# A change to a kernel

A Trainium2 kernel in Tile. Each change is traced through the code before it is run; then its result is given, and at the end why.

## The inputs

From the reference program:

~~~python
D_MODEL = 1024
BATCH = 1
SEQ = 512
DEPTH = 2
CONV_WIDTH = 31
RET_HEADS = 4
RET_QK_DIM = D_MODEL
RET_V_DIM = 2 * D_MODEL
RET_HEAD_QK = RET_QK_DIM // RET_HEADS
RET_HEAD_V = RET_V_DIM // RET_HEADS
RET_CHUNK = 128
ROPE_BASE = 10000.0
FFN_DIM = 2816
FFN_CONV_WIDTH = 3
N_MIXERS = 2
N_CONV_LAYERS = (DEPTH + 1) // 2
N_RET_LAYERS = DEPTH // 2
EPS = 1e-6
kernel_name = "hybrid_conformer_conv_retnet_convffn"
_drawn_inputs = setup_inputs
def setup_inputs(seed: int = 0) -> dict:
    key = jax.random.key(seed)
    ks = jax.random.split(key, 20)
    D, F = D_MODEL, FFN_DIM
    na, nb = N_CONV_LAYERS, N_RET_LAYERS
    def nrm(k, shape, scale):
        return jax.random.normal(k, shape, dtype=jnp.float32) * scale
    ret_in = 2 * RET_QK_DIM + 2 * RET_V_DIM
    return {
        "x": nrm(ks[0], (BATCH, SEQ, D), 1.0),
        "positions": jnp.broadcast_to(jnp.arange(SEQ, dtype=jnp.int32)[None, :], (BATCH, SEQ)),
        "conv_w_in": nrm(ks[1], (na, D, 2 * D), D ** -0.5),
        "conv_dw_w": nrm(ks[2], (na, CONV_WIDTH, D), CONV_WIDTH ** -0.5),
        "conv_dw_b": nrm(ks[3], (na, D), 0.01),
        "conv_ln_g": 1.0 + nrm(ks[4], (na, D), 0.01),
        "conv_ln_b": nrm(ks[5], (na, D), 0.01),
        "conv_w_out": nrm(ks[6], (na, D, D), D ** -0.5),
        "ret_w_in": nrm(ks[7], (nb, D, ret_in), D ** -0.5),
        "ret_gn_g": 1.0 + nrm(ks[8], (nb, RET_V_DIM), 0.01),
        "ret_w_out": nrm(ks[9], (nb, RET_V_DIM, D), RET_V_DIM ** -0.5),
        "ffn_w_in": nrm(ks[10], (DEPTH, D, 2 * F), D ** -0.5),
        "ffn_dw_w": nrm(ks[11], (DEPTH, FFN_CONV_WIDTH, F), FFN_CONV_WIDTH ** -0.5),
        "ffn_dw_b": nrm(ks[12], (DEPTH, F), 0.01),
        "ffn_w_out": nrm(ks[13], (DEPTH, F, D), F ** -0.5),
        "norm_mix_g": 1.0 + nrm(ks[14], (DEPTH, D), 0.01),
        "norm_ffn_g": 1.0 + nrm(ks[15], (DEPTH, D), 0.01),
        "final_g": 1.0 + nrm(ks[16], (D,), 0.01),
    }
def setup_inputs(seed=0):
    import zlib
    import numpy as np
    out = dict(_drawn_inputs(seed))
    spreads = {}
    factors = {'conv_dw_b': 3.586,
     'conv_ln_g': 6.156,
     'conv_ln_b': 6.655,
     'ret_gn_g': 8.0,
     'ffn_dw_b': 7.971,
     'norm_mix_g': 4.522,
     'norm_ffn_g': 5.243,
     'final_g': 5.711}
    for name, (base, spread) in spreads.items():
        noise = np.random.default_rng([zlib.crc32(name.encode()), seed]).standard_normal(out[name].shape)
        drawn = base * np.exp(spread * noise) if base else spread * noise
        out[name] = __import__('jax').numpy.asarray(drawn.astype(out[name].dtype))
    for name, factor in factors.items():
        out[name] = (out[name] * factor).astype(out[name].dtype)
    return out
~~~

## The kernel

This version passes the check below. Lines that stand in the diff are not repeated here, as marked.

~~~python
from contextlib import ExitStack
import numpy as np
import concourse.bass as bass
import concourse.tile as tile
from concourse import mybir
from concourse._compat import with_exitstack
F32 = mybir.dt.float32
F32R = mybir.dt.float32r
I32 = mybir.dt.int32
AF = mybir.ActivationFunctionType
ALU = mybir.AluOpType
PSUM = bass.MemoryType.PSUM
P = 128
D = 1024
S = 512
KD = D // P
NTB = S // P
CW = 31
H = 4
DK = 256
DV = 512
F = 2816
# ... lines 23 to 30 stand in the diff
    v = 0x28BE60DB9391054A7F09D5F47D4D377036D8A5664F10E4107F9458EAF7AEF158
    parts, shift = [], 256
    for i in range(4):
        w = (v >> (shift - 18 - 16 * i)) & (0x3FFFF if i == 0 else 0xFFFF)
        parts.append(float(w) * 2.0 ** (-18 - 16 * i))
    return parts
@with_exitstack
def trunk(ctx, tc, x, positions, conv_w_in, conv_dw_w, conv_dw_b, conv_ln_g, conv_ln_b, conv_w_out,
          ret_w_in, ret_gn_g, ret_w_out, ffn_w_in, ffn_dw_w, ffn_dw_b, ffn_w_out,
          norm_mix_g, norm_ffn_g, final_g, ident_d, decay_d, invf_d, out):
    nc = tc.nc
    pe, act, dve, pool = nc.tensor, nc.scalar, nc.vector, nc.gpsimd
    cp = ctx.enter_context(tc.tile_pool(name="cp", bufs=1))
    wp = ctx.enter_context(tc.tile_pool(name="wp", bufs=1))
    xp = ctx.enter_context(tc.tile_pool(name="xp", bufs=1))
    sp = ctx.enter_context(tc.tile_pool(name="sp", bufs=4))
    pp = ctx.enter_context(tc.tile_pool(name="pp", bufs=8, space=PSUM))
    def psum(name):
        return pp.tile([P, S], F32, tag="ps", name=name)
    descs = []
    def cols(w, r0, nk, c0, ncol):
        descs.append((w[r0:r0 + nk * P, c0:c0 + ncol].rearrange("(k p) c -> p k c", p=P), nk, ncol))
    for c in range(4):
        cols(conv_w_in[0], 0, 8, 256 * c, 256)
        cols(conv_w_in[0], 0, 8, D + 256 * c, 256)
    for g in range(2):
        for kc in range(2):
            cols(conv_w_out[0], 512 * kc, 4, 512 * g, 512)
    def ffn_descs(l):
        for f0, f1 in HALVES:
            for f in range(f0, f1, 2):
                cols(ffn_w_in[l], 0, 8, f * P, 256)
                cols(ffn_w_in[l], 0, 8, F + f * P, 256)
            for g in range(2):
                for f in range(f0, f1, 4):
                    cols(ffn_w_out[l], f * P, min(4, f1 - f), 512 * g, 512)
    ffn_descs(0)
    def qk_descs(h):
        for part in range(2):
            cols(ret_w_in[0], 0, 8, D * part + DK * h, DK)
    def vg_descs(h, part):
        for kc in range(2):
            cols(ret_w_in[0], 512 * kc, 4, 2 * D + 2 * D * part + DV * h, DV)
    def ro_descs(h):
        for g in range(2):
            cols(ret_w_out[0], DV * h, 4, 512 * g, 512)
# ... lines 77 to 85 stand in the diff
    ffn_descs(1)
    state = {"emitted": 0, "used": 0}
    ready = {}
    def emit_weights(i):
        src, nk, ncol = descs[i]
        n = nk * ncol
        raw = wp.tile([P, 2048], F32, tag="wr", bufs=3, name=f"wr{i}")
        rv = raw[:, :n].rearrange("p (k c) -> p k c", k=nk)
        nc.sync.dma_start(rv, src)
        per = 1024 // ncol
        his, los = [], []
        for s in range(0, n, 1024):
            hi = wp.tile([P, 1024], F32R, tag="wh", bufs=4, name=f"wh{i}_{s}")
            lo = wp.tile([P, 1024], F32R, tag="wl", bufs=4, name=f"wl{i}_{s}")
            act.copy(hi, raw[:, s:s + 1024])
            dve.tensor_tensor(out=lo, in0=raw[:, s:s + 1024], in1=hi.bitcast(F32), op=ALU.subtract)
            his.append(hi)
            los.append(lo)
        def at(k, c0, c1):
# ... lines 105 to 115 stand in the diff
        pe.matmul(ps, wh, xh, start=first, stop=False)
        pe.matmul(ps, wl, xh, start=False, stop=False)
        pe.matmul(ps, wh, xl, start=False, stop=last)
    ident = cp.tile([P, P], F32, name="ident")
    act.dma_start(ident, ident_d)
    ones = cp.tile([P, P], F32, name="ones")
    pool.memset(ones, 1.0)
    def row_params(name, srcs):
        n = sum(s.shape[0] for s in srcs)
        dst = cp.tile([P, n], F32, name=name)
        r = sp.tile([P, P], F32, tag="rows", bufs=2, name=name + "r")
        o = 0
        for s in srcs:
            act.dma_start(r[o:o + s.shape[0], :], s)
            o += s.shape[0]
        ps = psum(name + "p")
        pe.transpose(ps[:, :n], r[:n, :], ident[:n, :n])
        act.copy(dst, ps[:, :n])
        return dst
    def rows(ap):
        return ap.rearrange("(r p) -> r p", p=P)
    gains = row_params("gains", [rows(norm_mix_g[0]), rows(norm_mix_g[1]), rows(norm_ffn_g[0]), rows(norm_ffn_g[1]),
                                 rows(conv_dw_b[0]), rows(conv_ln_g[0]), rows(conv_ln_b[0])])
    mix_g = [gains[:, 0:8], gains[:, 8:16]]
    ffn_g = [gains[:, 16:24], gains[:, 24:32]]
    dwb, lng, lnb = gains[:, 32:40], gains[:, 40:48], gains[:, 48:56]
    xT = [cp.tile([P, S], F32, name=f"xT{k}") for k in range(KD)]
    def rsqrt_small(v, n, name):
        t = sp.tile([P, 8], I32, tag="rq_i", name=name + "i")[:, :n]
        y = sp.tile([P, 8], F32, tag="rq_y", name=name + "y")[:, :n]
# ... lines 146 to 171 stand in the diff
        if gain is None:
            act.copy(hi, src)
            dve.tensor_tensor(out=lo, in0=src, in1=hi.bitcast(F32), op=ALU.subtract)
        else:
# ... lines 176 to 255 stand in the diff
        mean = cv.tile([P, S], F32, tag="mean", bufs=1, name="mean")
        act.activation(mean, pmean, AF.Copy, scale=1.0 / D)
# ... lines 258 to 313 stand in the diff
            act.activation(t, t, AF.Silu)
            pool.tensor_tensor(out=t, in0=t, in1=norm.rb, op=ALU.mult)
# ... lines 316 to 321 stand in the diff
    def rotary_tables(rp):
        posi = rp.tile([P, S], I32, tag="r0", name="posi")
        act.dma_start(posi, positions.partition_broadcast(P))
        invf = cp.tile([P, 1], F32, name="invf")
        act.dma_start(invf, invf_d)
        ang = rp.tile([P, S], F32, tag="r1", name="ang")
        pool.tensor_copy(ang, posi)
        pool.tensor_scalar(out=ang, in0=ang, scalar1=invf, scalar2=None, op0=ALU.mult)
        c = [rp.tile([P, S], F32, tag=f"rc{j}", name=f"rc{j}") for j in range(3)]
        dve.tensor_scalar(out=c[0].bitcast(I32), in0=ang.bitcast(I32), scalar1=-65536, scalar2=None, op0=ALU.bitwise_and)
        pool.tensor_tensor(out=ang, in0=ang, in1=c[0], op=ALU.subtract)
        dve.tensor_scalar(out=c[1].bitcast(I32), in0=ang.bitcast(I32), scalar1=-65536, scalar2=None, op0=ALU.bitwise_and)
        pool.tensor_tensor(out=c[2], in0=ang, in1=c[1], op=ALU.subtract)
        q = inv_two_pi_parts()
# ... lines 336 to 384 stand in the diff
                    dve.tensor_tensor(out=a, in0=ps[c], in1=cos, op=ALU.mult)
                    dve.tensor_tensor(out=b, in0=ps[1 - c], in1=sin, op=ALU.mult)
                    pool.tensor_tensor(out=a, in0=a, in1=b, op=ALU.add if c else ALU.subtract)
                    qk.append(split(a, f"qk{h}{part}{c}", ("qkh", "qkl"), rt6))
            return qk
        def ret_vg(h, part):
            res = []
            if part:
                gn = rt.tile([P, DV], F32, tag="gn", bufs=1, name=f"gn{h}")
                act.dma_start(gn, ret_gn_g[:, DV * h:DV * (h + 1)].partition_broadcast(P))
            ps = [psum(f"vg{h}{part}{tb}") for tb in range(NTB)]
            for kc in range(2):
                w = weights()
                for tb in range(NTB):
                    for k in range(4):
                        kk = 4 * kc + k
                        xh, xl = n2.xs[kk]
                        mm3(ps[tb], xh[:, tb * P:(tb + 1) * P], xl[:, tb * P:(tb + 1) * P], *w(k, 0, 512),
                            kk == 0, kk == KD - 1)
            for tb in range(NTB):
                rc = n2.r[:, tb:tb + 1]
                if part == 0:
                    res.append(split(ps[tb], f"v{h}{tb}", ("vh", "vl"), rt6, rc))
                else:
                    g = rt.tile([P, DV], F32, tag="gg", bufs=4, name=f"gg{h}{tb}")
                    act.activation(g, ps[tb], AF.Silu, scale=rc)
                    pool.tensor_tensor(out=g, in0=g, in1=gn, op=ALU.mult)
                    res.append(g)
            return res
        def ret_scores(h, qk):
            (q0, q1, k0, k1) = qk
            dm = rt.tile([P, S], F32, tag="dm", bufs=1, name=f"dm{h}")
            act.dma_start(dm, decay_d[h])
            sc = []
            for j in range(NTB):
                n = S - j * P
                ps = psum(f"sc{h}{j}")
                for d, (q, kk) in enumerate(((q0, k0), (q1, k1))):
                    sl = slice(j * P, (j + 1) * P)
                    mm3(ps[:, :n], kk[0][:, sl], kk[1][:, sl], q[0][:, j * P:], q[1][:, j * P:], d == 0, d == 1)
                t = rt.tile([P, S], F32, tag="sct", bufs=2, name=f"sct{h}{j}")
                dve.tensor_tensor(out=t[:, :n], in0=ps[:, :n], in1=dm[:, :n], op=ALU.mult)
                hi = rt.tile([P, n], F32R, tag=f"sch{j}", bufs=1, name=f"sch{h}{j}")
                lo = rt.tile([P, n], F32R, tag=f"scl{j}", bufs=1, name=f"scl{h}{j}")
                act.copy(hi, t[:, :n])
                dve.tensor_tensor(out=lo, in0=t[:, :n], in1=hi.bitcast(F32), op=ALU.subtract)
                sc.append((hi, lo))
            return sc
        def ret_o(h, sc, v, gg):
            mv = sp.tile([P, NTB, 2], F32, tag="mv", bufs=2, name=f"mv{h}")
            pso = []
            for i in range(NTB):
                ps = psum(f"o{h}{i}")
                for j in range(i + 1):
                    sl = slice((i - j) * P, (i - j + 1) * P)
                    mm3(ps, sc[j][0][:, sl], sc[j][1][:, sl], *v[j], j == 0, j == i)
                st = sp.tile([P, 6], F32, tag="bst", bufs=2, name=f"bst{h}{i}")
                dve.bn_stats(st, ps)
                dve.bn_aggr(mv[:, i, :], st)
                pso.append(ps)
            var = sp.tile([P, NTB], F32, tag="gvar", bufs=2, name=f"gvar{h}")
            dve.tensor_scalar(out=var, in0=mv[:, :, 1], scalar1=EPS, scalar2=None, op0=ALU.add)
            r = rsqrt_small(var, NTB, f"gr{h}")
            nb = sp.tile([P, NTB], F32, tag="gnb", bufs=2, name=f"gnb{h}")
            dve.scalar_tensor_tensor(out=nb, in0=mv[:, :, 0], scalar=-1.0, in1=r, op0=ALU.mult, op1=ALU.mult)
            for i in range(NTB):
                t = rt.tile([P, DV], F32, tag="sct", bufs=2, name=f"on{h}{i}")
                act.activation(t, pso[i], AF.Identity, scale=r[:, i:i + 1], bias=nb[:, i:i + 1])
                pool.tensor_tensor(out=gg[i], in0=gg[i], in1=t, op=ALU.mult)
        def ret_t(h, gg):
            ys = []
            for e in range(4):
                ps = psum(f"yt{h}{e}")
                for i in range(NTB):
                    pe.transpose(ps[:, i * P:(i + 1) * P], gg[i][:, e * P:(e + 1) * P], ident)
                ys.append(split(ps, f"yt{h}{e}", ("yth", "ytl"), rt4))
            return ys
        rt6 = es.enter_context(tc.tile_pool(name="rt6", reuse_waits="tile", bufs=4))
        rt4 = es.enter_context(tc.tile_pool(name="rt4", reuse_waits="tile", bufs=4))
        qk = ret_qk(0)
# ... lines 465 to 480 stand in the diff
        xt = [lp.tile([P, D], F32, name=f"xt{tb}") for tb in range(NTB)]
        fgb = lp.tile([P, D], F32, name="fgb")
# ... lines 483 to 489 stand in the diff
                        ps = psum(f"xo{tb}{kh}")
                        for k in range(4):
                            pe.transpose(ps[:, k * P:(k + 1) * P], xT[4 * kh + k][:, tb * P:(tb + 1) * P], ident)
                        act.copy(xt[tb][:, kh * 512:(kh + 1) * 512], ps)
            nk = len(ys)
            for g in range(2):
                ps = [psum(f"lo{n}{g}{tb}") for tb in range(NTB)]
                for k0 in range(0, nk, 4):
                    w = weights()
                    kn = min(4, nk - k0)
                    for tb in range(NTB):
                        for k in range(kn):
                            yh, yl = ys[k0 + k]
                            mm3(ps[tb], yh[:, tb * P:(tb + 1) * P], yl[:, tb * P:(tb + 1) * P], *w(k, 0, 512),
                                k0 + k == 0, k0 + k == nk - 1)
                for tb in range(NTB):
                    d = xt[tb][:, g * 512:(g + 1) * 512]
                    dve.tensor_tensor(out=d, in0=ps[tb], in1=d, op=ALU.add)
                    if n == 1 and g == 1:
                        for q in range(2):
                            j = xp.tile([P, S], F32, tag="nsq", bufs=2, name=f"junk{tb}{q}")
                            act.activation(j, xt[tb][:, q * 512:(q + 1) * 512], AF.Square, accum_out=ssq[:, tb, q:q + 1])
                        vv = sp.tile([P, 1], F32, tag="fv", name=f"fv{tb}")
                        dve.tensor_tensor(out=vv, in0=ssq[:, tb, 0:1], in1=ssq[:, tb, 1:2], op=ALU.add)
                        dve.tensor_scalar(out=vv, in0=vv, scalar1=1.0 / D, scalar2=EPS, op0=ALU.mult, op1=ALU.add)
                        r = rsqrt_small(vv, 1, f"fr{tb}")
                        dve.scalar_tensor_tensor(out=xt[tb], in0=xt[tb], scalar=r, in1=fgb, op0=ALU.mult, op1=ALU.mult)
                        nc.sync.dma_start(out[0, tb * P:(tb + 1) * P, :], xt[tb])
    assert state["used"] == len(descs)
_INS = ['x', 'positions', 'conv_w_in', 'conv_dw_w', 'conv_dw_b', 'conv_ln_g', 'conv_ln_b', 'conv_w_out',
        'ret_w_in', 'ret_gn_g', 'ret_w_out', 'ffn_w_in', 'ffn_dw_w', 'ffn_dw_b', 'ffn_w_out',
        'norm_mix_g', 'norm_ffn_g', 'final_g']
def _constants():
    ident = np.eye(P, dtype=np.float32)
    gamma = 1.0 - np.exp2(-5.0 - np.arange(H, dtype=np.float64))
    dist = np.arange(S)[None, :] - np.arange(P)[:, None]
    decay = np.where(dist[None] >= 0, gamma[:, None, None] ** np.maximum(dist, 0)[None], 0.0) * DK ** -0.5
    e = np.arange(0, DK, 2, dtype=np.float32) / np.float32(DK)
    invf = np.float32(1.0) / np.power(np.float64(10000.0), e.astype(np.float64)).astype(np.float32)
    return {"ident": ident, "decay": decay.astype(np.float32), "invf": invf.astype(np.float32).reshape(P, 1)}
def kernel(**inputs):
    import concourse.bacc as _bacc
    from concourse.bass_utils import run_bass_kernel_spmd as _run
    nc = _bacc.Bacc("TRN2", target_bir_lowering=False, num_devices=1)
    arrays, args = {}, []
    def give(name, a):
        a = np.ascontiguousarray(a)
        arrays[f"in_{name}_dram"] = a
        args.append(nc.dram_tensor(f"in_{name}_dram", a.shape, mybir.dt.from_np(a.dtype), kind="ExternalInput").ap())
    for name in _INS:
        give(name, inputs[name])
    for name, a in _constants().items():
        give(name, a)
    args.append(nc.dram_tensor("out_0_dram", (1, S, D), F32, kind="ExternalOutput").ap())
    with tile.TileContext(nc, schedule_with_timeline_sim=True) as tc:
        trunk(tc, *args)
    r = _run(nc, [arrays], core_ids=[0])
    return r.results[0]["out_0_dram"]
~~~

## The check

Each version is built for the chip and then run in the instruction-level simulator with its race detector on. The run must end, and the outputs must be finite and agree with the reference within bounds. A version can fail by a data race, a semaphore race, a deadlock, NaN or inf, wrong values, a read of memory that it has not written, or a refusal by the build. The simulator fills memory that was never written with NaN and refuses most reads of bytes that still belong to an earlier tile. Tile gives a tile its slot at its first write; tiles of one tag take their slots in the order in which the code first writes them, while other ready work may be reordered; a deadlock over slots is found when the kernel is built. The race detector takes semaphore waits and drains, with what follows from them, as order. Queue order serves between TensorE's matmuls and transposes, except in the row-tile case below; on another engine it does not order a compute instruction's write after an earlier compute instruction's read, whatever the distance. It also counts as data races, when nothing orders them, two engines on one PSUM bank and 32-partition quadrant, reads included; two matmuls from different row tiles of one tiling mode into one bank and quadrant; and two Pool instructions in which different Q7 cores both read or both write the same 16 partitions, the cores being counted from each operand's start partition. A wait on an engine's compute instruction covers its earlier compute instructions. Most reads of SBUF or PSUM bytes last written under another tensor's name are refused, padding included.

## Change 1, to the kernel above

~~~diff
--- before.py
+++ after.py
@@ -23,8 +23,8 @@
 NF = F // P
 EPS = 1e-6
 HALVES = [(0, 12), (12, 22)]
-N_PE = 4
-N_PL = 7
+N_PE = [0, 4, 4, 4, 4, 4, 8, 10]
+N_PL = [11, 11, 11, 11, 11, 11, 10, 8]
 MAGIC = 12582912.0
 TWO_PI = float(np.float32(6.283185))
 def inv_two_pi_parts():
@@ -77,9 +77,9 @@
     qk_descs(0)
     for h in range(H):
         vg_descs(h, 0)
+        vg_descs(h, 1)
         if h:
             ro_descs(h - 1)
-        vg_descs(h, 1)
         if h + 1 < H:
             qk_descs(h + 1)
     ro_descs(H - 1)
@@ -105,11 +105,13 @@
             o = (k % per) * ncol
             return his[k // per][:, o + c0:o + c1], los[k // per][:, o + c0:o + c1]
         ready[i] = at
+    def weights_ahead(n):
+        while state["emitted"] < min(state["used"] + n, len(descs)):
+            emit_weights(state["emitted"])
+            state["emitted"] += 1
     def weights(ahead=1):
         i = state["used"]
-        while state["emitted"] < min(i + 1 + ahead, len(descs)):
-            emit_weights(state["emitted"])
-            state["emitted"] += 1
+        weights_ahead(1 + ahead)
         state["used"] += 1
         return ready.pop(i)
     def mm3(ps, wh, wl, xh, xl, first, last):
@@ -146,26 +148,32 @@
         c = sp.tile([P, 8], F32, tag="rq_c", name=name + "c")[:, :n]
         dve.tensor_scalar(out=t, in0=v.bitcast(I32), scalar1=1, scalar2=None, op0=ALU.logical_shift_right)
         dve.tensor_scalar(out=y.bitcast(I32), in0=t, scalar1=-1.0, scalar2=float(0x5F3759DF), op0=ALU.mult, op1=ALU.add)
-        for _ in range(4):
+        for _ in range(3):
             dve.scalar_tensor_tensor(out=c, in0=y, scalar=-0.5, in1=y, op0=ALU.mult, op1=ALU.mult)
             dve.tensor_tensor(out=c, in0=c, in1=v, op=ALU.mult)
             dve.scalar_tensor_tensor(out=y, in0=c, scalar=1.5, in1=y, op0=ALU.add, op1=ALU.mult)
         return y
-    def rstd_from(acc, scale, name, bufs=2):
-        ps = psum(name + "s")
-        for tb in range(NTB):
-            pe.matmul(ps[:, tb:tb + 1], acc[:, tb * P:(tb + 1) * P], ones[:, 0:1], start=True, stop=True)
-        v = sp.tile([P, NTB], F32, tag="rs_v", name=name + "v")
-        dve.tensor_scalar(out=v, in0=ps[:, :NTB], scalar1=scale, scalar2=EPS, op0=ALU.mult, op1=ALU.add)
-        r = rsqrt_small(v, NTB, name)
-        pb = psum(name + "b")
-        for tb in range(NTB):
-            dg = sp.tile([P, P], F32, tag="diag", name=f"{name}d{tb}")
-            dve.tensor_scalar(out=dg, in0=ident, scalar1=r[:, tb:tb + 1], scalar2=None, op0=ALU.mult)
-            pe.matmul(pb[:, tb * P:(tb + 1) * P], ones, dg, start=True, stop=True)
-        rb = xp.tile([P, S], F32, tag="rbc", bufs=bufs, name=name + "r")
-        act.copy(rb, pb)
-        return r, rb
+    class Rstd:
+        def __init__(self, name):
+            self.name = name
+        def stats(self, acc):
+            name = self.name
+            ps = psum(name + "s")
+            for tb in range(NTB):
+                pe.transpose(ps[:, tb * P:(tb + 1) * P], acc[:, tb * P:(tb + 1) * P], ident)
+            v = sp.tile([P, NTB], F32, tag="rs_v", name=name + "v")
+            dve.tensor_reduce(out=v, in_=ps.rearrange("p (t f) -> p t f", f=P), axis=mybir.AxisListType.X, op=ALU.add)
+            dve.tensor_scalar(out=v, in0=v, scalar1=1.0 / D, scalar2=EPS, op0=ALU.mult, op1=ALU.add)
+            self.r = rsqrt_small(v, NTB, name)
+        def bcast(self):
+            name = self.name
+            dg = xp.tile([P, NTB, P], F32, tag="nsq", bufs=2, name=name + "d")
+            dve.tensor_tensor(out=dg, in0=ident[:, None, :].to_broadcast([P, NTB, P]),
+                              in1=self.r[:, :, None].to_broadcast([P, NTB, P]), op=ALU.mult)
+            pb = psum(name + "b")
+            pe.matmul(pb, ones, dg.rearrange("p t f -> p (t f)"), start=True, stop=True)
+            self.rb = xp.tile([P, S], F32, tag="rbc", bufs=2, name=name + "r")
+            act.copy(self.rb, pb)
     def split(src, name, tags, hp, gain=None):
         hi = hp.tile([P, S], F32R, tag=tags[0], name=name + "h")
         lo = hp.tile([P, S], F32R, tag=tags[1], name=name + "l")
@@ -176,80 +184,134 @@
             act.activation(hi, src, AF.Copy, scale=gain)
             dve.scalar_tensor_tensor(out=lo, in0=src, scalar=gain, in1=hi.bitcast(F32), op0=ALU.mult, op1=ALU.subtract)
         return hi, lo
-    class Norm:
+    class Norm(Rstd):
         def __init__(self, gain, name):
-            self.gain, self.name, self.xs = gain, name, []
+            super().__init__(name)
+            self.gain, self.xs = gain, []
             self.acc = xp.tile([P, S], F32, tag="nacc", bufs=1, name=name + "acc")
         def add(self, k):
             self.xs.append(split(xT[k], f"{self.name}x{k}", ("xh", "xl"), xp8, self.gain[:, k:k + 1]))
-            if k == 0:
-                act.activation(self.acc, xT[k], AF.Square)
-            else:
-                sq = xp.tile([P, S], F32, tag="nsq", bufs=2, name=f"{self.name}sq{k}")
-                act.activation(sq, xT[k], AF.Square)
-                pool.tensor_tensor(out=self.acc, in0=self.acc, in1=sq, op=ALU.add)
-        def finish(self):
-            self.r, self.rb = rstd_from(self.acc, 1.0 / D, self.name)
-            return self
+            square_into(self.acc, xT[k], k, self.name)
+        def stats(self):
+            super().stats(self.acc)
+    def square_into(acc, src, k, name):
+        if k == 0:
+            act.activation(acc, src, AF.Square)
+        else:
+            sq = xp.tile([P, S], F32, tag="nsq", bufs=2, name=f"{name}sq{k}")
+            act.activation(sq, src, AF.Square)
+            (pool if k < KD - 1 else dve).tensor_tensor(out=acc, in0=acc, in1=sq, op=ALU.add)
     xp8 = ctx.enter_context(tc.tile_pool(name="xp8", bufs=8))
+    def proj_out(ins, name, norm):
+        nk = len(ins)
+        for g in range(2):
+            ps = [psum(f"{name}{g}_{c}") for c in range(4)]
+            for k0 in range(0, nk, 4):
+                w = weights()
+                kn = min(4, nk - k0)
+                for c in range(4):
+                    for k in range(kn):
+                        mm3(ps[c], *w(k, c * P, (c + 1) * P), *ins[k0 + k],
+                            k0 + k == 0, k0 + k == nk - 1)
+            for c in range(4):
+                m = 4 * g + c
+                dve.tensor_tensor(out=xT[m], in0=ps[c], in1=xT[m], op=ALU.add)
+                if norm is not None:
+                    norm.add(m)
+    PAD = CW - 1
     with ExitStack() as es:
         cv = es.enter_context(tc.tile_pool(name="cv", reuse_waits="tile", bufs=2))
-        xin = []
+        xin, xps = [], [psum(f"xn{k}") for k in range(KD)]
         for tb in range(NTB):
             t = cv.tile([P, D], F32, tag="xin", bufs=4, name=f"xin{tb}")
             nc.sync.dma_start(t, x[0, tb * P:(tb + 1) * P, :])
             xin.append(t)
-        n0 = Norm(mix_g[0], "n0")
-        for k in range(KD):
-            ps = psum(f"xt{k}")
-            for tb in range(NTB):
-                pe.transpose(ps[:, tb * P:(tb + 1) * P], xin[tb][:, k * P:(k + 1) * P], ident)
-            (act.copy if k % 2 else dve.tensor_copy)(xT[k], ps)
-            n0.add(k)
-        n0.finish()
+        weights_ahead(2)
+        ss0 = sp.tile([P, NTB, 2], F32, tag="ss0", bufs=1, name="ss0")
+        v0 = sp.tile([P, NTB], F32, tag="v0", bufs=1, name="v0")
+        for tb in range(NTB):
+            t = xin[tb]
+            xn = cv.tile([P, D], F32, tag="xnn", bufs=2, name=f"xnn{tb}")
+            act.activation(xn[:, :512], t[:, :512], AF.Square, accum_out=ss0[:, tb, 0:1])
+            dve.tensor_tensor(out=xn[:, 512:], in0=t[:, 512:], in1=t[:, 512:], op=ALU.mult)
+            dve.tensor_reduce(out=ss0[:, tb, 1:2], in_=xn[:, 512:], axis=mybir.AxisListType.X, op=ALU.add)
+            v = v0[:, tb:tb + 1]
+            dve.tensor_tensor(out=v, in0=ss0[:, tb, 0:1], in1=ss0[:, tb, 1:2], op=ALU.add)
+            dve.tensor_scalar(out=v, in0=v, scalar1=1.0 / D, scalar2=EPS, op0=ALU.mult, op1=ALU.add)
+            r = rsqrt_small(v, 1, f"n0{tb}")
+            dve.tensor_scalar(out=xn, in0=t, scalar1=r, scalar2=None, op0=ALU.mult)
+            for k in range(KD):
+                pe.transpose(xps[k][:, tb * P:(tb + 1) * P], xn[:, k * P:(k + 1) * P], ident)
+        x0 = [split(xps[k], f"n0x{k}", ("xh", "xl"), xp8, mix_g[0][:, k:k + 1]) for k in range(KD)]
         dwr = conv_dw_w[0].rearrange("t (k p) -> (t k) p", p=P)
         dw = [row_params("dwA", [dwr[0:124]]), row_params("dwB", [dwr[124:248]])]
         def tap(t, k):
             r = t * KD + k
             return dw[r // 124][:, r % 124:r % 124 + 1]
-        PAD = CW - 1
-        cs = []
-        pmean = None
-        for i in range(KD):
-            if i % 2 == 0:
-                wa = weights(ahead=2)
-                wg = weights(ahead=2)
-            sl = slice((i % 2) * P, (i % 2) * P + P)
-            pg, pa = psum(f"cg{i}"), psum(f"ca{i}")
-            for ps, w in ((pg, wg), (pa, wa)):
-                for k in range(KD):
-                    mm3(ps, *w(k, sl.start, sl.stop), *n0.xs[k], k == 0, k == KD - 1)
+        cs, hps, pls, paccs = {}, {}, {}, {}
+        def conv_mm(i, which):
+            ps = psum(f"c{which}{i}")
+            w = wts[which]
+            o = (i % 2) * P
+            for k in range(KD):
+                mm3(ps, *w(k, o, o + P), *x0[k], k == 0, k == KD - 1)
+            return ps
+        def conv_glu(i, pg, pa):
             g = cv.tile([P, S], F32, tag="cgr", name=f"cgr{i}")
-            dve.tensor_tensor(out=g, in0=pg, in1=n0.rb, op=ALU.mult)
-            act.activation(g, g, AF.Sigmoid)
-            pool.tensor_tensor(out=g, in0=g, in1=n0.rb, op=ALU.mult)
-            hp = cv.tile([P, PAD + S], F32, tag="hp", name=f"hp{i}")
+            act.activation(g, pg, AF.Sigmoid)
+            hp = cv.tile([P, PAD + S], F32, tag="hp", bufs=4, name=f"hp{i}")
             pool.memset(hp[:, :PAD], 0.0)
             dve.tensor_tensor(out=hp[:, PAD:], in0=pa, in1=g, op=ALU.mult)
-            pacc = psum(f"cacc{i}")
-            t = 0
-            for t in range(N_PE):
-                dg = cv.tile([P, P], F32, tag="dwd", bufs=4, name=f"dwd{i}_{t}")
-                act.activation(dg, ident, AF.Copy, scale=tap(t, i))
-                pe.matmul(pacc, dg, hp[:, t:t + S], start=t == 0, stop=t == N_PE - 1)
-            pl = cv.tile([P, S], F32, tag="pla", name=f"pla{i}")
-            for n, t in enumerate(range(N_PE, N_PE + N_PL)):
+            hps[i] = hp
+        def conv_pool_taps(i):
+            hp = hps[i]
+            pl = cv.tile([P, S], F32, tag="pla", bufs=2, name=f"pla{i}")
+            pls[i] = pl
+            for n in range(N_PL[i]):
+                t = N_PE[i] + n
                 if n == 0:
                     act.activation(pl, hp[:, t:t + S], AF.Identity, scale=tap(t, i), bias=dwb[:, i:i + 1])
                 else:
                     tm = cv.tile([P, S], F32, tag="plt", bufs=3, name=f"plt{i}_{t}")
                     act.activation(tm, hp[:, t:t + S], AF.Copy, scale=tap(t, i))
                     pool.tensor_tensor(out=pl, in0=pl, in1=tm, op=ALU.add)
-            for t in range(N_PE + N_PL, CW):
-                dve.scalar_tensor_tensor(out=pacc, in0=hp[:, t:t + S], scalar=tap(t, i), in1=pacc, op0=ALU.mult, op1=ALU.add)
+        def conv_pe_taps(i):
+            hp = hps[i]
+            paccs[i] = psum(f"cacc{i}")
+            for t in range(N_PE[i]):
+                dg = cv.tile([P, P], F32, tag="dwd", bufs=4, name=f"dwd{i}_{t}")
+                act.activation(dg, ident, AF.Copy, scale=tap(t, i))
+                pe.matmul(paccs[i], dg, hp[:, t:t + S], start=t == 0, stop=t == N_PE[i] - 1)
+        def conv_dve_taps(i):
+            hp, pacc = hps[i], paccs[i]
+            for t in range(N_PE[i] + N_PL[i], CW):
+                if t == N_PL[i] and not N_PE[i]:
+                    dve.tensor_scalar(out=pacc, in0=hp[:, t:t + S], scalar1=tap(t, i), scalar2=None, op0=ALU.mult)
+                else:
+                    dve.scalar_tensor_tensor(out=pacc, in0=hp[:, t:t + S], scalar=tap(t, i), in1=pacc, op0=ALU.mult, op1=ALU.add)
             c = cv.tile([P, S], F32, tag="cs", bufs=8, name=f"cs{i}")
-            dve.tensor_tensor(out=c, in0=pacc, in1=pl, op=ALU.add)
-            cs.append(c)
+            dve.tensor_tensor(out=c, in0=pacc, in1=pls[i], op=ALU.add)
+            cs[i] = c
+        wts = {}
+        for i in range(KD):
+            if i % 2 == 0:
+                wts["a"] = weights(ahead=2)
+                wts["g"] = weights(ahead=2)
+            pg = conv_mm(i, "g")
+            if i:
+                conv_pe_taps(i - 1)
+            pa = conv_mm(i, "a")
+            conv_glu(i, pg, pa)
+            if i:
+                conv_dve_taps(i - 1)
+            conv_pool_taps(i)
+        conv_pe_taps(KD - 1)
+        conv_dve_taps(KD - 1)
+        for k in range(KD):
+            ps = psum(f"xt{k}")
+            for tb in range(NTB):
+                pe.transpose(ps[:, tb * P:(tb + 1) * P], xin[tb][:, k * P:(k + 1) * P], ident)
+            act.copy(xT[k], ps)
         pmean = psum("cmean")
         for i in range(KD):
             pe.matmul(pmean, ones, cs[i], start=i == 0, stop=i == KD - 1)
@@ -258,56 +320,43 @@
         acc = xp.tile([P, S], F32, tag="nacc", bufs=1, name="lnacc")
         for i in range(KD):
             (pool if i % 4 == 3 else dve).tensor_tensor(out=cs[i], in0=cs[i], in1=mean, op=ALU.subtract)
-            if i == 0:
-                act.activation(acc, cs[i], AF.Square)
-            else:
-                sq = xp.tile([P, S], F32, tag="nsq", bufs=2, name=f"lnsq{i}")
-                act.activation(sq, cs[i], AF.Square)
-                pool.tensor_tensor(out=acc, in0=acc, in1=sq, op=ALU.add)
-        _, rb = rstd_from(acc, 1.0 / D, "ln")
+            square_into(acc, cs[i], i, "ln")
+        ln = Rstd("ln")
+        ln.stats(acc)
+        ln.bcast()
         zs = []
         for i in range(KD):
-            (pool if i % 4 == 3 else dve).tensor_tensor(out=cs[i], in0=cs[i], in1=rb, op=ALU.mult)
+            (pool if i % 4 == 3 else dve).tensor_tensor(out=cs[i], in0=cs[i], in1=ln.rb, op=ALU.mult)
             act.activation(cs[i], cs[i], AF.Silu, scale=lng[:, i:i + 1], bias=lnb[:, i:i + 1])
             zs.append(split(cs[i], f"z{i}", ("xh", "xl"), xp8))
-        def proj_out(ins, name, norm):
-            nk = len(ins)
-            for g in range(2):
-                ps = [psum(f"{name}{g}_{c}") for c in range(4)]
-                for k0 in range(0, nk, 4):
-                    w = weights()
-                    kn = min(4, nk - k0)
-                    for c in range(4):
-                        for k in range(kn):
-                            mm3(ps[c], *w(k, c * P, (c + 1) * P), *ins[k0 + k],
-                                k0 + k == 0, k0 + k == nk - 1)
-                for c in range(4):
-                    m = 4 * g + c
-                    dve.tensor_tensor(out=xT[m], in0=ps[c], in1=xT[m], op=ALU.add)
-                    if norm is not None:
-                        norm.add(m)
         n1 = Norm(ffn_g[0], "n1")
         proj_out(zs, "co", n1)
-        n1.finish()
     fr = [ffn_dw_w[l].rearrange("t (k p) -> (t k) p", p=P) for l in range(2)]
     fw = [row_params(f"fw{l}", [fr[l], rows(ffn_dw_b[l])]) for l in range(2)]
-    def ffn_half(fp, l, norm, f0, f1):
-        ys = []
-        for f in range(f0, f1):
+    def ffn_half(fp, l, norm, f0, f1, hooks=(), side=None):
+        ys, wt, mid = [], {}, {}
+        hooks = list(hooks)
+        def mm(f):
             if f % 2 == 0:
-                wa = weights()
-                wu = weights()
-            sl = slice((f % 2) * P, (f % 2) * P + P)
-            pa, pu = psum(f"fa{l}_{f}"), psum(f"fu{l}_{f}")
-            for ps, w in ((pa, wa), (pu, wu)):
+                wt["a"] = weights()
+                wt["u"] = weights()
+            o = (f % 2) * P
+            mid[f] = []
+            for which in "au":
+                ps = psum(f"f{which}{l}_{f}")
                 for k in range(KD):
-                    mm3(ps, *w(k, sl.start, sl.stop), *norm.xs[k], k == 0, k == KD - 1)
+                    mm3(ps, *wt[which](k, o, o + P), *norm.xs[k], k == 0, k == KD - 1)
+                mid[f].append(ps)
+                if hooks:
+                    hooks.pop(0)()
+        def evac(f):
+            pa, pu = mid.pop(f)
+            def wc(j):
+                return fw[l][:, j * NF + f:j * NF + f + 1]
             ap = fp.tile([P, 2 + S], F32, tag="ap", bufs=2, name=f"ap{l}_{f}")
             pool.memset(ap[:, :2], 0.0)
             dve.tensor_tensor(out=ap[:, 2:], in0=pa, in1=norm.rb, op=ALU.mult)
             t = fp.tile([P, S], F32, tag="ft", bufs=3, name=f"ft{l}_{f}")
-            def wc(j):
-                return fw[l][:, j * NF + f:j * NF + f + 1]
             act.activation(t, ap[:, 2:], AF.Identity, scale=wc(2), bias=wc(3))
             dve.scalar_tensor_tensor(out=t, in0=ap[:, 1:1 + S], scalar=wc(1), in1=t, op0=ALU.mult, op1=ALU.add)
             dve.scalar_tensor_tensor(out=t, in0=ap[:, 0:S], scalar=wc(0), in1=t, op0=ALU.mult, op1=ALU.add)
@@ -316,6 +365,13 @@
             y = fp.tile([P, S], F32, tag="fy", bufs=2, name=f"fy{l}_{f}")
             dve.tensor_tensor(out=y, in0=pu, in1=t, op=ALU.mult)
             ys.append(split(y, f"y{l}_{f}", ("yh", "yl"), fp))
+            if side is not None:
+                next(side, None)
+        mm(f0)
+        for f in range(f0 + 1, f1):
+            mm(f)
+            evac(f - 1)
+        evac(f1 - 1)
         return ys
     cos = cp.tile([P, S], F32, name="cos")
     sin = cp.tile([P, S], F32, name="sin")
@@ -336,49 +392,58 @@
         turn = rp.tile([P, S], F32, tag="r2", name="turn")
         p = rp.tile([P, S], F32, tag="r0", name="prod")
         n = rp.tile([P, S], F32, tag="r1", name="near")
-        def reduce(dst, src):
+        def turns(dst, src):
             pool.tensor_scalar(out=n, in0=src, scalar1=MAGIC, scalar2=-MAGIC, op0=ALU.add, op1=ALU.add)
             pool.tensor_tensor(out=dst, in0=src, in1=n, op=ALU.subtract)
+        yield
         first = True
         for j, parts in ((0, 4), (1, 3), (2, 3)):
             for i in reversed(range(parts)):
                 pool.tensor_scalar(out=p, in0=c[j], scalar1=q[i], scalar2=None, op0=ALU.mult)
                 if (i, j) == (0, 0):
-                    reduce(p, p)
+                    turns(p, p)
                 if first:
-                    reduce(turn, p)
+                    turns(turn, p)
                     first = False
                 else:
-                    reduce(p, p)
+                    turns(p, p)
                     pool.tensor_tensor(out=turn, in0=turn, in1=p, op=ALU.add)
-        reduce(turn, turn)
+                yield
+        turns(turn, turn)
         act.activation(sin, turn, AF.Sin, scale=TWO_PI)
         pool.tensor_scalar(out=turn, in0=turn, scalar1=0.25, scalar2=None, op0=ALU.add)
-        reduce(turn, turn)
+        turns(turn, turn)
         act.activation(cos, turn, AF.Sin, scale=TWO_PI)
     with ExitStack() as es:
         fp = es.enter_context(tc.tile_pool(name="f0", reuse_waits="tile", bufs=12))
         rp = es.enter_context(tc.tile_pool(name="rot", reuse_waits="tile", bufs=1))
         n2 = Norm(mix_g[1], "n2")
+        rot = rotary_tables(rp)
         for n, (f0, f1) in enumerate(HALVES):
-            ys = ffn_half(fp, 0, n1, f0, f1)
-            if n == 0:
-                rotary_tables(rp)
+            ys = ffn_half(fp, 0, n1, f0, f1, () if n else (n1.stats, n1.bcast), None if n else rot)
             proj_out(ys, f"fo{n}", n2 if n else None)
-        n2.finish()
+        for _ in rot:
+            pass
     with ExitStack() as es:
         rt = es.enter_context(tc.tile_pool(name="rt", reuse_waits="tile", bufs=2))
         n3 = Norm(ffn_g[1], "n3")
-        pool.tensor_tensor(out=cos, in0=cos, in1=n2.rb, op=ALU.mult)
-        pool.tensor_tensor(out=sin, in0=sin, in1=n2.rb, op=ALU.mult)
+        def fold():
+            pool.tensor_tensor(out=cos, in0=cos, in1=n2.rb, op=ALU.mult)
+            pool.tensor_tensor(out=sin, in0=sin, in1=n2.rb, op=ALU.mult)
+        hooks = [n2.stats, n2.bcast, fold]
         def ret_qk(h):
-            qk = []
+            qk, pss = [], []
             for part in range(2):
                 w = weights()
                 ps = [psum(f"qk{h}{part}{c}") for c in range(2)]
+                pss.append(ps)
                 for c in range(2):
                     for k in range(KD):
                         mm3(ps[c], *w(k, c * P, (c + 1) * P), *n2.xs[k], k == 0, k == KD - 1)
+                    if hooks:
+                        hooks.pop(0)()
+            for part in range(2):
+                ps = pss[part]
                 for c in range(2):
                     a = rt.tile([P, S], F32, tag="rta", bufs=2, name=f"rta{h}{part}{c}")
                     b = rt.tile([P, S], F32, tag="rtb", bufs=2, name=f"rtb{h}{part}{c}")
@@ -465,16 +530,15 @@
         ys = None
         for h in range(H):
             v = ret_vg(h, 0)
-            if h:
-                proj_out(ys, f"ro{h - 1}", None)
             sc = ret_scores(h, qk)
             gg = ret_vg(h, 1)
             ret_o(h, sc, v, gg)
+            if h:
+                proj_out(ys, f"ro{h - 1}", None)
             if h + 1 < H:
                 qk = ret_qk(h + 1)
             ys = ret_t(h, gg)
         proj_out(ys, f"ro{H - 1}", n3)
-        n3.finish()
     with ExitStack() as es:
         fp = es.enter_context(tc.tile_pool(name="f1", reuse_waits="tile", bufs=12))
         lp = es.enter_context(tc.tile_pool(name="lp", reuse_waits="tile", bufs=1))
@@ -483,7 +547,7 @@
         act.dma_start(fgb, final_g.partition_broadcast(P))
         ssq = sp.tile([P, NTB, 2], F32, tag="ssq", bufs=1, name="ssq")
         for n, (f0, f1) in enumerate(HALVES):
-            ys = ffn_half(fp, 1, n3, f0, f1)
+            ys = ffn_half(fp, 1, n3, f0, f1, () if n else (n3.stats, n3.bcast))
             if n == 0:
                 for tb in range(NTB):
                     for kh in range(2):
~~~

### Trace

1. The diff, hunk by hunk.
 - `N_PE` and `N_PL` become lists of eight.
 - Descriptors: `vg_descs(h, 1)` moves ahead of `ro_descs(h - 1)`.
 - `weights_ahead` is split out of `weights`.
 - `rsqrt_small` runs 3 rounds instead of 4.
 - `rstd_from` becomes `Rstd.stats` and `Rstd.bcast` (PSUM tag `ps`, tags `nsq`, `rbc`; tag `diag` goes).
 - `Norm` inherits; `square_into` puts the last add on DVE.
 - `proj_out` moves outward.
 - Conv: the first norm is made in token layout (`xnn`, `ss0`, `v0`), `xps` takes eight banks, the PE and DVE taps lag one block, `hp` has 4 slots, and `xT` is filled later.
 - FFN: `mm`/`evac` are skewed, with `hooks` and `side`.
 - Rotary becomes a generator.
 - Retention: hooks sit in `ret_qk`, both parts run before evacuation, and `proj_out` moves after `ret_o`.

2. Weight order. The list gives qk(0); h=0: vg(0,0), vg(0,1), qk(1); h=1: vg(1,0), vg(1,1), ro(0), qk(2); h=3: vg(3,0), vg(3,1), ro(2); then ro(3). The code runs `ret_qk(0)`, and per head `ret_vg(h, 0)`, scores (no weights), `ret_vg(h, 1)`, `ret_o`, `proj_out` of h-1, `ret_qk(h + 1)`. Every shape and position agrees.

3. `weights_ahead(1 + ahead)` loops to `used + 1 + ahead`, the old bound. The early `weights_ahead(2)` emits 0 and 1: two `wh` tiles each, filling 4 slots. At the first `weights(ahead=2)` descriptor 2 is emitted, and it needs slots that 0 and 1 hold, freed in block i=1. Matmuls of i=0 and i=1 need only 0 and 1. No cycle.

4. Rsqrt accuracy: a start error near 3.4e-2 goes to about 1.8e-3, 5e-6, then below fp32 rounding. Three rounds suffice.

5. `Rstd.stats`: transposes put acc[d, token] at partition token, column tb*128+d. `ps.rearrange("p (t f) -> p t f", f=P)` reduced on X gives [128, 4], the sum over d, then 1/D and EPS. That equals the old ones-matmul. One bank holds 512 fp32. VectorE may read PSUM, and only one input is in PSUM.

6. `bcast`: dg[p, t, f] = ident[p, f] * r[p, t], 2048 bytes, the size of `nsq`. `ones` times dg gives r of token f in block t on all partitions, N=512 within a bank. Both inputs start at partition 0, so the Vector hang rule does not apply. All of dg is written by the one instruction.

7. Does a late `stats` lose `nacc` (1 slot)? `n2` is constructed before `n1.stats`, but n2's acc is first written in `proj_out` of n=1, after the n1 stats read. n3's acc is first written in the last retention `proj_out`, after the n2 stats. The slot goes at first write, so no cycle follows.

8. Is `rb` set before use? In `ffn_half`, `mm(f0)` runs stats after the "a" group and bcast after the "u" group; `evac(f0)` comes after `mm(f0 + 1)`. In `ret_qk(0)` the pops run stats, bcast, fold at three of four groups, and evacuation loops after them. Half 1 has no hooks and reuses `norm.rb`. `n2.r` stays in `rq_y` (4 slots) through `ret_vg(3, 1)`; gr0 to gr2 take three others, and gr3 comes after that last read.

9. The first norm. For tb=0: ACT squares 512 columns with `accum_out`, DVE squares and reduces the rest, then v, r, and `xn` is rewritten whole from `t`. r is per token on partitions. Transposes place xn into `xps[k][:, 0:128]`; by tb=3 all 512 columns of eight banks are written. A transpose without accumulation clears only bits, not data, by the Trainium skill's PSUM page, so earlier quarters remain. Does the eighth bank exist? `gains` is copied out first and depends on none of these. `xnn` has 2 slots; tb=2 waits on tb=0's transposes, which need all eight banks but not the later `dwA` bank, which is first written after them.

10. `x0` splits read PSUM on ACT with an AP scale, and DVE with in0 in PSUM and in1 in SBUF: one PSUM input. Same-bank accesses by two engines are ordered by Tile. The product is x*rstd*gain, so dropping `n0.rb` from both gate and value is right: sigmoid(pg) and pa*g.

11. Taps. i=0: N_PE 0, N_PL 11: pool taps 0-10, DVE 11-30; at t=11 `t == N_PL[i] and not N_PE[i]` is true, so `tensor_scalar` writes all of pacc before any read. i=1: PE 0-3, pool 4-14, DVE 15-30. i=6: 0-7, 8-17, 18-30. i=7: 0-9, 10-17, 18-30. All 31 taps occur once, the bias once in `pl`. VectorE writes fp32 to PSUM, which is legal.

12. Skew. At i=1: pg, pe taps 0, pa, `conv_glu(1)`, dve taps 0, pool taps 1. hp[0] and hp[1] live in 4 slots; pls[0] and pls[1] in 2, with pls[0] read before pls[2] is written. Banks: pg, cacc, pa, next pg: under 8. `wts` changes only at even i, before both groups. cs has all eight keys after the tail calls.

13. `xT` is written by `act.copy(xT[k], ps)` from retained `xin` (4 tiles, 4 slots) before `proj_out` reads it. The z splits take `xh` slots freed after the conv matmuls of i=7.

14. FFN banks: fa0, n1s, fu0, n1b, fa1, fu1: six at most. Retention: four qk banks plus s and b: six. `ret_o` holds four while `proj_out` wants four: eight; the pso releases need DVE, ACT, Pool and `sct`.

15. Rotary: yields number 1+4+3+3=11. Twelve `evac` calls give twelve `next`, and the twelfth runs the sin/cos tail; `for _ in rot` drains any rest inside the pool's scope. prod and near take `r0` and `r1` after the last reads of posi and ang. cos and sin exist before `fold`.

16. ys of head h-1 are now read after `ret_o(h)`, before `ret_t(h)` rewrites the four `yth` slots. gg of h is rewritten after `ret_t(h-1)`. `xT` additions commute.

17. Space: cv is about 16384+8192+4096+8672+4096+6144+2048+16384+2048 = 68064 bytes. The f0 pair, unchanged, holds 24 `yh`/`yl` tiles (49152), 12288 of rotary and about 14 KB more, so it is larger. cv is not the peak.

18. Weighing: no ordering, slot or value fault was found. The riskiest new access is the DVE read of `cacc0` without a matmul before it, closed by the `tensor_scalar` branch at t=11. Next is the broadcast product in `bcast`, closed by its shapes. The forecast is that the version passes.

Verdict before the run: it passes the check (chance of passing: 88 in 100).

### Result

The version passed the check.

## Why change 1 passed

A near version read memory that it had not written, or went out of bounds:

~~~text
RuntimeError: Attempt to read data for psum tensor cacc0_430 (id: 15) accessed memory that's potentially conflicting with
  - xn0_100 (line 49, id: 2)
  - dwAp_289 (line 49, id: 10)
~~~

From that version to this one:

~~~diff
--- before.py
+++ after.py
@@ -286,5 +286,5 @@
             hp, pacc = hps[i], paccs[i]
             for t in range(N_PE[i] + N_PL[i], CW):
-                if t == 0:
+                if t == N_PL[i] and not N_PE[i]:
                     dve.tensor_scalar(out=pacc, in0=hp[:, t:t + S], scalar1=tap(t, i), scalar2=None, op0=ALU.mult)
                 else:
~~~

The riskiest place is block 0's accumulator bank. `N_PE[0]` is now 0, so `conv_pe_taps(0)` creates `cacc0` and its matmul loop never runs. In the old code the four PE taps, with `start=t == 0`, wrote the bank before VectorE accumulated into it.

Now the first writer must be VectorE. Its loop starts at `N_PE[0] + N_PL[0]` = 0 + 11 = 11. There `t == N_PL[i] and not N_PE[i]` holds, so `tensor_scalar` writes all 512 columns without reading `pacc`. Taps 12 to 30 then read bytes written under `cacc0`.

In the near version the test was `t == 0`. With t running from 11 to 30 it is never true, so tap 11 took `scalar_tensor_tensor` with `in1=pacc`. The message names exactly that: a read of `cacc0` in a bank last written as `xn0` and `dwAp`. The rule, that most reads of bytes last written under another tensor's name are refused, is the check's and the message shows such a refusal.

For blocks 1 to 7 `N_PE[i]` is at least 4, so matmuls write the bank first and the branch stays off.

On a chip. No chip run of this version is shown, and a pass in the simulator leaves that open.

The trace in hindsight. The forecast was right. Step 11 decided it: it ran block 0's taps (pool 0 to 10, DVE 11 to 30) and found that `tensor_scalar` writes `pacc` before any read; step 18 named the same access as the riskiest. Recounted: the taps of blocks 1, 6 and 7, the about 68064 bytes of `cv`, the 11 yields against 12 `next` calls, and the `rq_y` slots all agree. The pass settles, for the build and simulator, the doubts over slots and banks in steps 3, 7, 12 and 14, and over three rsqrt rounds in step 4. The message fits step 9's order too: `dwAp` is named in the bank that `xn0` had.

To carry over. When a per-block table lets an accumulator's matmul count fall to zero, evaluate the replacement first-write condition at the loop's real starting index, and check that it fires before any instruction that also reads the accumulator.
